# A change to a kernel

A Trainium2 kernel in raw Bass. Each change is traced through the code before it is run; then its result is given, and at the end why.

## The inputs

From the reference program:

~~~python
D_MODEL = 1024
BATCH = 1
SEQ = 256
DEPTH = 2
F32 = jnp.float32
EPS = 1e-6
MEM_LEN = 256
MAX_POS_OFFSET = 1024
SSM_WIDTH = 512
SSM_GROUP = 16
SSM_GROUPS = SSM_WIDTH // SSM_GROUP
SSM_STATE = 64
DT_MIN = 1e-3
DT_MAX = 1e-1
ATT_HEAD_DIM = 64
ATT_SLOTS = 4
DIL_PAIRS = ((128, 1), (512, 4), (2048, 16))
N_DIL = len(DIL_PAIRS)
ATT_HEADS = ATT_SLOTS * N_DIL
ATT_WIDTH = ATT_HEADS * ATT_HEAD_DIM
ATT_OUT = ATT_SLOTS * ATT_HEAD_DIM
BLOCK = 128
ROPE_THETA = 10000.0
X_HEADS = 4
X_HEAD_DIM = 128
X_WIDTH = X_HEADS * X_HEAD_DIM
N_BRANCH = 3
IN_COLS = SSM_WIDTH + 3 * ATT_WIDTH + X_WIDTH + N_BRANCH * D_MODEL
D_FF = 2816
N_EXPERTS = 8
TOP_K = 2
D_FF_EXPERT = 3584
N_DENSE = (DEPTH + 1) // 2
N_MOE = DEPTH // 2
kernel_name = 'hybrid_s5_dilated_memory_moe_block'
~~~

The reference program's inputs, by name, type and shape:

~~~text
x: float32 [1, 256, 1024]
mem: float32 [1, 256, 1024]
positions: int32 [1, 256]
norm_mix: float32 [2, 1024]
w_in: float32 [2, 1024, 6400]
ssm_a_re: float32 [2, 32, 64]
ssm_a_im: float32 [2, 32, 64]
ssm_log_dt: float32 [2, 32]
ssm_b_re: float32 [2, 32, 64, 16]
ssm_b_im: float32 [2, 32, 64, 16]
ssm_c_re: float32 [2, 32, 16, 64]
ssm_c_im: float32 [2, 32, 16, 64]
ssm_d: float32 [2, 512]
ssm_w_glu: float32 [2, 512, 1024]
w_ssm_out: float32 [2, 512, 1024]
att_q_norm: float32 [2, 64]
att_k_norm: float32 [2, 64]
w_att_out: float32 [2, 256, 1024]
norm_mem: float32 [2, 1024]
w_mem_kv: float32 [2, 1024, 1024]
mem_q_norm: float32 [2, 128]
mem_k_norm: float32 [2, 128]
w_mem_out: float32 [2, 512, 1024]
w_o: float32 [2, 1024, 1024]
norm_ffn: float32 [2, 1024]
ffn_w_gate: float32 [1, 1024, 2816]
ffn_w_up: float32 [1, 1024, 2816]
ffn_w_down: float32 [1, 2816, 1024]
moe_w_router: float32 [1, 1024, 8]
moe_w_gate: float32 [1, 8, 1024, 3584]
moe_w_up: float32 [1, 8, 1024, 3584]
moe_w_down: float32 [1, 8, 3584, 1024]
~~~

## The kernel

This version passes the check below. Parts that the changes do not touch are left out, as marked.

~~~python
import math
from contextlib import ExitStack
import numpy as np
import concourse.bass as bass
from concourse import mybir
F32 = mybir.dt.float32
F32R = mybir.dt.float32r
I32 = mybir.dt.int32
ALU = mybir.AluOpType
ACT = mybir.ActivationFunctionType
AX = mybir.AxisListType
P = 128
BANK = 512
# ... lines 14 to 21 left out
def decoder_trunk(nc, x_in, mem_in, positions, norm_mix, w_in, a_re, a_im, log_dt, b_re, b_im,
# ... lines 23 to 25 left out
    _, SEQ, D = x_in.shape
    MEM = mem_in.shape[1]
    L = norm_mix.shape[0]
    C = SEQ // P
    KD = D // P
    COLS = w_in.shape[2]
    GROUPS, STATE = a_re.shape[1:]
    GCH = b_re.shape[3]
    SSM = GROUPS * GCH
    KS = SSM // P
    NJ = GROUPS * STATE // P
    HD = g_q.shape[1]
# ... lines 38 to 41 left out
    HEADS = NG * SLOTS
    AW = HEADS * HD
    XD = g_mq.shape[1]
    XW = w_mem_kv.shape[2] // 2
    XH = XW // XD
    Q0, K0, V0, MQ0, GATE0 = SSM, SSM + AW, SSM + 2 * AW, SSM + 3 * AW, SSM + 3 * AW + XW
# ... lines 48 to 51 left out
    TILE = 2048
    KT = TILE // BANK
# ... lines 54 to 56 left out
    KV_TILES, IN_FULL = 4, COLS // BANK
# ... lines 58 to 66 left out
    def sem(name):
        if name not in sems:
            sems[name] = ctx.enter_context(nc.semaphore(name))
        return sems[name]
    def buffers(stack):
        return lambda name, shape, dt=F32: stack.enter_context(nc.sbuf_tensor(name, shape, dt))
    with ctx:
        sb = buffers(ctx)
        ps = ctx.enter_context(nc.psum_tensor("ps", [P, 8, BANK], F32))
# ... lines 76 to 81 left out
        hT = sb("hT", [P, KD, SEQ])
# ... lines 83 to 87 left out
        before = sb("before", [P, P])
# ... lines 89 to 98 left out
        dsk = sb("dsk", [P, L, KS])
# ... lines 100 to 107 left out
        uT = mb("uT", [P, KS, SEQ])
        gT = mb("gT", [P, KS, SEQ])
# ... lines 110 to 113 left out
        cT = mb("cT", [P, NJ, 2, 2 * GCH])
# ... lines 115 to 179 left out
        def flat(t):
            names = "abcd"[:len(t.shape) - 1]
            return t[:].rearrange(f"p {' '.join(names)} -> p ({' '.join(names)})")
# ... lines 183 to 192 left out
        soT = uT
        xT = "xT"
        oatt = z[:, :, Q0:Q0 + SLOTS * HD]
        oT = hT
        omem = z[:, :, MQ0:MQ0 + XW]
        omT = gT
        sig = z[:, :, K0:K0 + SSM]
        merged = h
        b_raw = z[:, 1, GATE0:GATE0 + 2 * NJ * GCH].rearrange("p (r j c) -> p r j c", r=2, j=NJ)
        b_bar = z[:, 1, GATE0 + 512:GATE0 + 512 + 2 * NJ * 2 * GCH].rearrange(
            "p (r j c) -> p r j c", r=2, j=NJ)
        b_tmp = z[:, 0, GATE0 + 1024:GATE0 + 1024 + NJ * GCH].rearrange("p (j c) -> p j c", j=NJ)
        b_tmp2 = z[:, 0, GATE0 + 1280:GATE0 + 1280 + NJ * GCH].rearrange("p (j c) -> p j c", j=NJ)
        sp16 = z[0:NJ, 0, GATE0 + 1536:GATE0 + 1536 + 12 * P].rearrange("j (i s) -> j i s", i=12)
        c_raw = z[:, 0, GATE0:GATE0 + 2 * 4 * P].rearrange("p (r q s) -> p r q s", r=2, q=4)
        def blocks(w, k0, k1, n0, n1):
            return w[k0 * P:k1 * P, n0:n1].rearrange("(k p) n -> p k n", p=P)
        def mix_tiles(l):
            t = [blocks(w_mem_kv[l], KT * i, KT * i + KT, BANK * n, BANK * n + BANK)
                 for n in range(2) for i in range(2)]
            t += [blocks(w_in[l], KT * i, KT * i + KT, BANK * n, BANK * n + BANK)
                  for n in range(IN_FULL) for i in range(2)]
            t += [blocks(w_in[l], 0, KD, IN_FULL * BANK, COLS)]
            t += [blocks(w_glu[l], 0, KT, BANK * n, BANK * n + BANK) for n in range(2)]
            t += [blocks(w_ssm_out[l], 0, KT, BANK * n, BANK * n + BANK) for n in range(2)]
            t += [blocks(w_att_out[l], 0, 2, 0, D)]
            t += [blocks(w_mem_out[l], 0, KT, BANK * n, BANK * n + BANK) for n in range(2)]
            t += [blocks(w_o[l], KT * i, KT * i + KT, BANK * n, BANK * n + BANK)
                  for n in range(2) for i in range(2)]
            assert len(t) == MIX_TILES
            return t
        full = [sem(f"tile_arrived_{r}") for r in range(R)]
        COL_TILES = 2 + IN_FULL + 1 + 2 + 1 + 3 * 2 + 2
        def tile_uses():
            uses, col, mid = [], 0, 0
            for count, per_column, others in ((KV_TILES, 2, 0), (2 * IN_FULL, 2, 0), (1, 1, 0), (2, 1, 0),
# ... lines 229 to 233 left out
                        uses.append(("middle_tiles_used", mid))
                    else:
                        col += 2 if per_column == 0.5 else 1
                        uses.append(("columns_done", col))
# ... lines 238 to 244 stand in the diff
            name, count = USES[i]
# ... lines 246 to 262 stand in the diff
            n = KD // 2 + l * sum(b for _, b in BATCHES)
            for key, b in BATCHES:
                n += b
                if key == name:
                    return n
        full_e = [sem(f"expert_tile_arrived_{r}") for r in range(RM)]
        params = sem("params_loaded")
        lparams = [sem(f"layer_params_loaded{l}") for l in range(L)]
# ... lines 271 to 275 left out
        def _(sp):
            def load(n, src, shift=0):
                if n >= R:
# ... lines 279 to 281 left out
                    else:
                        name, count = USES[i]
                        sp.wait_ge(sem(name), count + (0 if n < BASE[1] + R else {"columns_done": COL_TILES}.get(name, MIDDLE)))
# ... lines 285 to 291 left out
            for i, g in enumerate((norm_mix, norm_mem, norm_ffn)):
                for l in range(L):
                    if (i, l) != (1, 0):
                        sp.dma_start(gains[:, i, l, :], g[l].rearrange("(k p) -> p k", p=P)).then_inc(params, 16)
            for l in range(L):
                sp.dma_start(dsk[:, l, :], ssm_d[l].rearrange("(q p) -> p q", p=P)).then_inc(params, 16)
                sp.dma_start(gmq[:, l, 0:1], g_mq[l].rearrange("(p o) -> p o", o=1)).then_inc(params, 16)
                sp.dma_start(gmq[:, l, 1:2], g_mk[l].rearrange("(p o) -> p o", o=1)).then_inc(params, 16)
                sp.dma_start(gqk[:, l, 0, :], g_q[l:l + 1, :].to_broadcast([P, HD])).then_inc(params, 16)
                sp.dma_start(gqk[:, l, 1, :], g_k[l:l + 1, :].to_broadcast([P, HD])).then_inc(params, 16)
            sp.dma_start(pos_i[:], positions.rearrange("o (c p) -> p (o c)", p=P)).then_inc(sem("pos_loaded"), 16)
            for l in range(L):
# ... lines 304 to 323 left out
            sp.wait_ge(sem("slot_used"), L * (UNITS + 2))
            sp.wait_ge(sem("probsT_ready"), L * UNITS)
# ... lines 326 to 369 left out
        def _(pool):
            built = sem("pool_chain")
            n = [0]
            def chain(ins):
                n[0] += 1
                ins.then_inc(built, 1)
                pool.wait_ge(built, n[0])
# ... lines 377 to 399 left out
            for l in range(L):
# ... lines 401 to 408 left out
                rsqrt_mean(flat(rqk2), flat(rqk), HD, (sem("qk_squared"), l + 1), sem("qk_rs"))
                rsqrt_mean(flat(rm2), flat(rm), XD, (sem("mqk_squared"), l + 1), sem("mqk_rs"))
                rsqrt_mean(rs[:, 2:2 + C], ss[:, 2:2 + C], D, (sem("x_squared"), 2 * l + 2), sem("x_rs"))
        @block.tensor
        def _(pe):
# ... lines 414 to 434 left out
            acc = [0]
            split_tiles = [0]
            def part(n, i, tiles, lhs, k_tile, width=BANK):
                pair = 2 * (acc[0] % 2)
                if acc[0] >= 2 and i == 0:
                    pe.wait_ge(sem("columns_used"), acc[0] - 1)
                if lhs is xT:
                    m = split_tiles[0]
                    split_tiles[0] += 1
                    pe.wait_ge(sem("mixer_lo_ready"), m + 1)
                    w_hi = hi_m[:, m % 2, :].rearrange("p (k n) -> p k n", n=width)
                    w_lo = ring_lo[:, (n + i) % R, :].rearrange("p (k n) -> p k n", n=width)
                else:
                    w = tile(n + i, width)
                for c in range(C):
                    for k in range(k_tile):
                        kk = i * k_tile + k
                        o, t = ps[:, pair + c, 0:width], slice(c * P, (c + 1) * P)
                        first, end = kk == 0, kk == tiles * k_tile - 1
                        if lhs is xT:
                            last = split_product(o, xT_hi[:, kk, t], xT_lo[:, kk, t], w_hi[:, k, :], w_lo[:, k, :],
                                                 first, end)
                        else:
                            last = nc.tensor.matmul(o, lhs[:, kk, t], w[:, k, :], start=first, stop=end,
                                                    skip_group_check=True)
                if i < tiles - 1:
                    last.then_inc(sem("middle_tiles_used"), 1)
                else:
                    acc[0] += 1
                    last.then_inc(sem("columns_done"), 1)
            def columns(n, tiles, lhs, k_tile, width=BANK):
                for i in range(tiles):
                    part(n, i, tiles, lhs, k_tile, width)
            def mixer(l):
# ... lines 469 to 475 left out
                columns(n, 2, xT, KT)
                columns(n + 2, 2, xT, KT)
# ... lines 478 to 483 left out
                n_in = n
                columns(n, 2, hT, KT)
# ... lines 486 to 489 left out
                    batch([c_raw[:, r, q, :] for q in range(4)])
                pe.wait_ge(sem("columns_used"), acc[0])
                for q in range(0, KS, 2):
# ... lines 493 to 500 stand in the diff
                        j = 2 * v + i
                        o = 32 * (j % 4)
                        for r in range(2):
# ... lines 504 to 512 stand in the diff
                    for i in range(2):
                        j = 2 * v + i
# ... lines 515 to 523 stand in the diff
                    for i in range(0, HEADS // 2, 2):
                        o = Q0 + qk * AW + i * P
                        batch([z[:, c, o + d * P:o + (d + 1) * P] for d in range(2) for c in range(C)],
                              (sem("qk_ready"), l + 1))
# ... lines 528 to 570 left out
                for s in range(UNITS + 2):
                    if s >= 1:
                        pe.wait_ge(sem("slot_used"), (UNITS + 2) * l + s)
                    if 1 <= s <= UNITS:
                        pe.wait_ge(sem("probs_ready"), UNITS * l + s)
                    if s >= 2:
                        pe.wait_ge(sem("probsT_ready"), UNITS * l + s - 1)
                    if 1 <= s <= UNITS:
# ... lines 579 to 581 left out
                    if s < UNITS:
                        last = scores(s)
                    last.then_inc(sem("slot_done"), 1)
                    if s < len(FILL):
                        t, i = FILL[s]
                        if t == "glu":
                            if i == 0:
                                pe.wait_ge(sem("gelu_ready"), l + 1)
                            part(n_in + 2 * IN_FULL + 1 + i, 0, 1, gT, KS)
                        elif t == "transposes":
                            pe.wait_ge(sem("columns_used"), acc[0])
                            pair = 2 * (acc[0] % 2)
                            for q in range(KS):
                                for c in range(C):
                                    col = (q % 2 * C + c) * P
                                    last = nc.tensor.transpose(ps[:, pair + q // 2, col:col + P],
# ... lines 598 to 607 stand in the diff
                            part(n_in + 2 * t, 0, 1, xT, KD, 256)
                        else:
                            part(n_in + 2 * t, i, 2, xT, KT)
                n = n_in + 2 * IN_FULL + 5
                pe.wait_ge(sem("slot_used"), (UNITS + 2) * (l + 1))
# ... lines 613 to 618 stand in the diff
                        for t in range(2):
                            columns(n, 1, lhs, KS)
                            n += 1
                    else:
                        w = tile(n, D)
                        for half in range(2):
                            pair = 2 * (acc[0] % 2)
                            pe.wait_ge(sem("columns_used"), acc[0] - 1)
                            for c in range(C):
                                for k in range(2):
                                    last = nc.tensor.matmul(ps[:, pair + c, :], lhs[:, k, c * P:(c + 1) * P],
                                                            w[:, k, half * BANK:(half + 1) * BANK],
                                                            start=k == 0, stop=k == 1)
                            acc[0] += 1
# ... lines 633 to 638 left out
                columns(n, 2, xT, KT)
                columns(n + 2, 2, xT, KT)
# ... lines 641 to 647 left out
            def dense():
# ... lines 649 to 656 left out
                def act_transposes(f):
                    pe.wait_ge(sem("act_ready"), f)
                    for j in range(2):
                        for c in range(C):
                            last = nc.tensor.transpose(ps[:, 2, j * SEQ + c * P:j * SEQ + (c + 1) * P],
# ... lines 662 to 797 left out
        def _(act):
            emptied = [0]
            cols = [0]
# ... lines 801 to 824 left out
            def take_columns(dst):
                act.wait_ge(sem("columns_done"), cols[0] + 1)
                pair = 2 * (cols[0] % 2)
                last = nc.scalar.activation(dst, ps[:, pair:pair + 2, 0:dst.shape[2]], ACT.Copy)
                cols[0] += 1
                last.then_inc(sem("columns_used"), 1)
# ... lines 831 to 848 left out
            def mixer(l):
# ... lines 850 to 852 left out
                if l == 0:
# ... lines 854 to 870 left out
                    act.wait_ge(params, 16 * (3 * L - 1 + 5 * L))
# ... lines 872 to 879 left out
                nc.scalar.activation(sp16[:, 5, :], sp16[:, 9, :], ACT.Sin, scale=-1.0, bias=half_pi[0:NJ, :])
# ... lines 881 to 886 left out
                take_columns(kv[:, :, 0:BANK])
                take_columns(kv[:, :, BANK:2 * BANK])
                from_batch(lambda b: [(spT[:, 0:6, :], b[:, 0:6 * NJ].rearrange("p (i j) -> p i j", i=6), 1.0)])
                for q in range(0, KD, 2):
                    from_batch(pairs(hT, q, lambda k: gains[:, 0, l, k:k + 1]))
                take_columns(z[:, :, 0:BANK])
                for r in range(2):
                    from_batch(lambda b: [(bT[:, :, r, :], b.rearrange("p (q s) -> p q s", q=4), 1.0)])
                for r in range(2):
                    def moves(b):
                        v = b.rearrange("p (j g c) -> p j g c", g=2, c=GCH)
                        return [(cT[g * STATE:(g + 1) * STATE, :, r, g * GCH:(g + 1) * GCH],
# ... lines 899 to 902 left out
                for q in range(0, KS, 2):
                    from_batch(pairs(uT, q))
                act.wait_ge(sem("phase_ready"), l + 1)
                nc.scalar.activation(flat(sintab), flat(sintab), ACT.Sin, scale=TWO_PI)
                nc.scalar.activation(flat(costab), flat(costab), ACT.Sin, scale=-TWO_PI,
                                     bias=half_pi[:]).then_inc(sem("rotation_ready"), 1)
                take_columns(z[:, :, BANK:2 * BANK])
                def head_squares(src, o, dim, heads, sums, scrap):
                    act.wait_ge(sem("columns_used"), cols[0])
                    for c in range(C):
                        for hd in range(heads):
# ... lines 914 to 920 stand in the diff
                            last = head_squares(z, Q0 + i * AW, HD, HEADS,
                                                lambda c, hd: rqk[:, c, i * HEADS + hd:i * HEADS + hd + 1],
                                                lambda c, hd: hi_m[:, c, (i * HEADS + hd) * HD:(i * HEADS + hd + 1) * HD])
                            if i == 1:
                                last.then_inc(sem("qk_squared"), 1)
                    for i, (src, o) in enumerate(((z, MQ0), (kv, 0))):
                        if n == SQUARES_AT[2 + i]:
                            last = head_squares(src, o, XD, XH, lambda c, hd: rm[:, i, c, hd:hd + 1],
# ... lines 929 to 937 stand in the diff
                weights_high(l, 2)
                for qk in range(2):
                    for i in range(0, HEADS // 2, 2):
# ... lines 941 to 944 left out
                for s in range(UNITS + 2):
                    if 1 <= s <= UNITS:
                        w = (4 if s > ATT_UNITS else NG * ((s - 1) // SLOTS + 1)) * P
                        act.wait_ge(sem("slot_done"), (UNITS + 2) * l + s + 1)
                        nc.scalar.activation(pT[:, 0:w], flat_banks(6, 2)[:, 0:w], ACT.Copy).then_inc(
                            sem("probsT_ready"), 1)
                    if s < ATT_UNITS:
                        w = NG * (s // SLOTS + 1) * P
                        act.wait_ge(sem("max_ready"), UNITS * l + s + 1)
# ... lines 954 to 956 left out
                    elif s < UNITS:
                        c, hd = (s - ATT_UNITS) // 2, (s - ATT_UNITS) % 2 * 2
                        act.wait_ge(sem("max_ready"), UNITS * l + s + 1)
# ... lines 960 to 967 left out
                    if s < len(FILL):
                        t, i = FILL[s]
                        if t == "glu" and i == 1:
                            act.wait_ge(sem("columns_done"), cols[0] + 2)
                            pair = 2 * ((cols[0] + 1) % 2)
                            nc.scalar.activation(sig, ps[:, pair:pair + 2, :], ACT.Sigmoid).then_inc(
                                sem("glu_gate_ready"), 1)
                            act.wait_ge(sem("columns_used"), cols[0])
                            for c in range(C):
                                last = nc.scalar.activation(z[:, c, GATE0:GATE0 + D], z[:, c, GATE0:GATE0 + D],
                                                            ACT.Sigmoid)
                            last.then_inc(sem("ssm_gate_ready"), 1)
                            cols[0] += 2
                        elif t == "transposes":
                            act.wait_ge(sem("columns_done"), cols[0] + 1)
                            pair = 2 * (cols[0] % 2)
# ... lines 984 to 991 stand in the diff
                            take_columns(z[:, :, t * BANK:(t + 1) * BANK])
                for c in range(C):
                    last = nc.scalar.activation(z[:, c, GATE0 + D:COLS], z[:, c, GATE0 + D:COLS], ACT.Sigmoid)
                last.then_inc(sem("gates_ready"), 1)
# ... lines 996 to 1002 stand in the diff
                    b = ps[:, 4 + emptied[0] % 4, :]
                    nc.scalar.activation(xT_hi[:, q:q + 2, :], b.rearrange("p (k t) -> p k t", k=2),
                                         ACT.Copy).then_inc(sem("xT_hi_ready"), 1)
                    emptied[0] += 1
                weights_high(l, 2)
                cols[0] += 2
                act.wait_ge(sem("columns_used"), COL_TILES * (l + 1))
# ... lines 1010 to 1017 left out
            def dense():
# ... lines 1019 to 1024 left out
                for q in range(0, KD, 2):
                    def moves(b):
                        return [(hT_hi[:, q + i, :], b[:, i * SEQ:(i + 1) * SEQ], gains[:, 2, 0, q + i:q + i + 1])
# ... lines 1028 to 1066 left out
            def experts():
                def split(c, M, s, turn):
                    hi_part(ring_e[:, c % RM, :], (full_e[c % RM], 16 * (turn + 1)), M, s)
                act.wait_ge(sem("h_ready"), 2 * L + 1)
# ... lines 1071 to 1137 left out
        def _(dve):
# ... lines 1139 to 1141 left out
            def chain(ins):
                n[0] += 1
                ins.then_inc(done, 1)
                dve.wait_ge(done, n[0])
# ... lines 1146 to 1154 left out
            def weights_low(l, count=1):
                for _ in range(count):
# ... lines 1157 to 1160 left out
                    V.tensor_tensor(ring_lo[:, n % R, :], ring[:, n % R, :], hi_m[:, m % 2, :].bitcast(F32),
                                    ALU.subtract).then_inc(sem("mixer_lo_ready"), 1)
            operands = [0]
            def operand_low(batch):
                for q in range(0, KD, 2):
# ... lines 1166 to 1168 left out
                    V.tensor_tensor(xT_lo[:, q:q + 2, :], b.rearrange("p (k t) -> p k t", k=2),
                                    xT_hi[:, q:q + 2, :].bitcast(F32), ALU.subtract).then_inc(
# ... lines 1171 to 1206 left out
            def ssm_setup(l):
# ... lines 1208 to 1232 left out
                chain(V.tensor_tensor(s[:, 3, :], s[:, 3, :], s[:, 7, :], ALU.subtract))
                V.tensor_tensor(s[:, 0, :], s[:, 0, :], s[:, 0, :], ALU.mult)
                chain(V.tensor_tensor(s[:, 1, :], s[:, 1, :], s[:, 1, :], ALU.mult))
                chain(V.tensor_tensor(s[:, 0, :], s[:, 0, :], s[:, 1, :], ALU.add))
# ... lines 1237 to 1244 left out
                V.memset(cT[:], 0.0).then_inc(sem("cT_zero"), 1)
                dve.wait_ge(sem("transposed_used"), batches_to(l, "ssm"))
                f_re, f_im = spread(spT[:, 4, :], 2, GCH), spread(spT[:, 5, :], 2, GCH)
                for r, (p, q, op) in enumerate(((f_re, f_im, ALU.subtract), (f_im, f_re, ALU.add))):
# ... lines 1249 to 1258 left out
                for j in range(NJ):
                    last = V.tensor_scalar(costab[:, j, :], ramp[:], spT[:, 2, j:j + 1], ROUND, ALU.mult, ALU.add)
                chain(last)
                chain(V.tensor_scalar(flat(costab), flat(costab), ROUND, None, ALU.subtract))
                for j in range(NJ):
                    last = V.scalar_tensor_tensor(out=sintab[:, j, :], in0=ramp[:], scalar=spT[:, 3, j:j + 1],
                                                  in1=costab[:, j, :], op0=ALU.mult, op1=ALU.subtract)
                V.tensor_tensor(spT[:, 6, :], spT[:, 2, :], spT[:, 3, :], ALU.subtract)
                chain(last)
                chain(V.memset(stat[:, 0, 3:4], 0.0))
                for j in range(NJ):
                    last = V.scalar_tensor_tensor(out=sintab[:, j, :], in0=ramp[:], scalar=spT[:, 6, j:j + 1],
                                                  in1=sintab[:, j, :], op0=ALU.mult, op1=ALU.add)
                chain(last)
                chain(V.tensor_scalar(flat(sintab), flat(sintab), 0.4999999, -0.4999999, ALU.min, ALU.max))
                V.scalar_tensor_tensor(out=flat(costab), in0=flat(sintab), scalar=-1.0, in1=flat(sintab),
                                       op0=ALU.mult, op1=ALU.max).then_inc(sem("phase_ready"), 1)
            def ssm(l):
                dve.wait_ge(sem("rotation_ready"), l + 1)
                for v in range(NJ // 2):
# ... lines 1279 to 1311 stand in the diff
                for qk in range(2):
                    for r in range(2):
                        for half in range(2):
                            g = gqk[:, l, qk, half * 32:(half + 1) * 32]
                            last = V.tensor_tensor(rgain[:, qk, r, :, half * 32:(half + 1) * 32], rope[:, r],
                                                   spread(g, 1, C), ALU.mult)
                chain(last)
                dve.wait_ge(sem("columns_used"), COL_TILES * l + 2 + SSM_COLS - 1)
                qk = z[:, :, Q0:Q0 + 2 * AW]
                by_head = qk.rearrange("p c (h d) -> p c h d", d=HD)
                mq = z[:, :, MQ0:MQ0 + XW]
                mk = kv[:, :, 0:XW]
                for t, r in ((t1, 0), (t2, 1)):
                    for i in range(2):
                        for c in range(C):
                            w = slice(i * AW, (i + 1) * AW)
                            last = V.tensor_tensor(t[:, c, w].rearrange("p (h d) -> p h d", d=HD),
                                                   qk[:, c, w].rearrange("p (h d) -> p h d", d=HD),
                                                   spread(rgain[:, i, r, c, :], 1, HEADS), ALU.mult)
                chain(last)
                a = t1[:].rearrange("p c (h d) -> p c h d", d=HD)
                b = t2[:].rearrange("p c (h d) -> p c h d", d=HD)
                lo_, hi_ = slice(0, HD // 2), slice(HD // 2, HD)
                V.tensor_tensor(by_head[:, :, :, lo_], a[:, :, :, lo_], b[:, :, :, hi_], ALU.subtract)
                chain(V.tensor_tensor(by_head[:, :, :, hi_], b[:, :, :, lo_], a[:, :, :, hi_], ALU.add))
                dve.wait_ge(sem("qk_rs"), l + 1)
                V.tensor_tensor(by_head, by_head, spread(rqk2[:], 3, HD), ALU.mult).then_inc(sem("qk_ready"), 1)
                dve.wait_ge(sem("mqk_rs"), l + 1)
                for i, t in enumerate((mq, mk)):
# ... lines 1341 to 1345 left out
                V.tensor_tensor(xT_lo[:], hT[:], xT_hi[:].bitcast(F32), ALU.subtract).then_inc(
                    sem("input_lo_ready"), 1)
                weights_low(l)
            def attention(l):
# ... lines 1350 to 1362 left out
                for s in range(UNITS + 2):
                    dve.wait_ge(sem("slot_done"), (UNITS + 2) * l + s + 1)
                    if s >= 2:
                        last = take(s - 2)
                    if s < ATT_UNITS:
                        c = s // SLOTS
                        w = NG * (c + 1) * P
                        if s >= 2:
                            dve.wait_ge(sem("probs_ready"), UNITS * l + s - 1)
                        last = V.scalar_tensor_tensor(
                            out=sc[:, s % 2, 0:w], in0=ps[:, 4:6, :].rearrange("p b n -> p (b n)")[:, 0:w],
                            scalar=-HD ** -0.5, in1=mask[:, c * NG * P:c * NG * P + w], op0=ALU.mult, op1=ALU.subtract)
                        last.then_inc(sem("slot_used"), 1)
                        dve.wait_ge(sem("slot_used"), (UNITS + 2) * l + s + 1)
                        V.tensor_reduce(stat[:, s, 0:1], sc[:, s % 2, 0:w], AX.X, ALU.min).then_inc(sem("max_ready"), 1)
                    elif s < UNITS:
# ... lines 1379 to 1382 left out
                        dve.wait_ge(sem("slot_used"), (UNITS + 2) * l + s + 1)
# ... lines 1384 to 1387 left out
                    if s <= AHEAD:
                        weights_low(l)
                    if s == GLU_AT:
# ... lines 1391 to 1400 stand in the diff
                last = V.tensor_tensor(sout, ps[:, pair:pair + 2, :], sig, ALU.mult)
                last.then_inc(sem("columns_used"), 2)
                cols[0] += 2
            cols = [0]
            CT = 2 + IN_FULL + 1
            def gated(b, half, l):
                dve.wait_ge(sem("columns_done"), cols[0] + 1)
                pair = 2 * (cols[0] % 2)
                o = slice(half * BANK, (half + 1) * BANK)
                g = z[:, :, GATE0 + b * D + half * BANK:GATE0 + b * D + (half + 1) * BANK]
                if b == 0:
                    V.tensor_tensor(merged[:, :, o], ps[:, pair:pair + 2, :], g, ALU.mult).then_inc(
                        sem("columns_used"), 1)
                else:
                    V.tensor_tensor(g, ps[:, pair:pair + 2, :], g, ALU.mult).then_inc(sem("columns_used"), 1)
                dve.wait_ge(sem("columns_used"), cols[0] + 1)
                cols[0] += 1
                if b > 0:
                    last = V.tensor_tensor(merged[:, :, o], merged[:, :, o], g, ALU.add)
                    if b == 2 and half == 1:
                        last.then_inc(sem("merged_ready"), 1)
# ... lines 1422 to 1427 stand in the diff
                        weights_low(l)
                    for half in range(2):
                        gated(b, half, l)
                operand_low(batches_to(l, "mem_out"))
                weights_low(l, 3)
                for half in range(2):
                    dve.wait_ge(sem("columns_done"), cols[0] + 1)
                    pair = 2 * (cols[0] % 2)
                    o = slice(half * BANK, (half + 1) * BANK)
                    last = V.tensor_tensor(x[:, :, o], ps[:, pair:pair + 2, :], x[:, :, o], ALU.add)
                    last.then_inc(sem("columns_used"), 1)
                    cols[0] += 1
                dve.wait_ge(sem("x_rs"), 2 * l + 2)
                scale_rows(h, x, 2).then_inc(sem("h_ready"), 1)
            def lo_part(src, m, shift):
                dve.wait_ge(sem("hi_ready"), m + 1 + shift)
                last = V.tensor_tensor(lo[:, m % H, :], src, hi[:, m % H, :].bitcast(F32), ALU.subtract)
                last.then_inc(sem("lo_ready"), 1)
            def act_low(a):
                dve.wait_ge(sem("aT_hi_ready"), a)
                V.tensor_tensor(aT_lo[:], ps[:, 2, :], aT_hi[:].bitcast(F32), ALU.subtract).then_inc(
# ... lines 1449 to 1453 left out
            def dense():
# ... lines 1455 to 1458 left out
                for q in range(0, KD, 2):
                    dve.wait_ge(sem("hT_hi_ready"), q // 2 + 1)
                    for i in range(2):
                        b = ps[:, 4 + (batches_to(0, "merged") + q // 2) % 4, i * SEQ:(i + 1) * SEQ]
                        last = V.scalar_tensor_tensor(out=hT_lo[:, q + i, :], in0=b, scalar=gains[:, 2, 0, q + i:q + i + 1],
                                                      in1=hT_hi[:, q + i, :].bitcast(F32), op0=ALU.mult,
                                                      op1=ALU.subtract)
# ... lines 1466 to 1489 left out
            def route():
# ... lines 1491 to 1512 left out
                V.tensor_tensor(lg[:], lg[:], spread(rstat[:, 0:2], 2, NE), ALU.subtract).then_inc(
# ... lines 1514 to 1528 left out
            def experts():
# ... lines 1530 to 1539 left out
                def gathered_low(count):
                    dve.wait_ge(sem("xe_hi_ready"), count)
                    V.tensor_tensor(xe_lo[:], xe[:], xe_hi[:].bitcast(F32), ALU.subtract).then_inc(
# ... lines 1543 to 1545 left out
                def add_rows(e_here, e):
                    dve.wait_ge(sem("added"), 4 * e + 1)
                    for c in range(C):
                        for half in range(2):
# ... lines 1550 to 1552 left out
                            V.scalar_tensor_tensor(x[:, c, o], ps[:, ADD_BANKS[i], :],
                                                   gate[:, c, bass.ds(e_here, 1)], x[:, c, o], ALU.mult,
                                                   ALU.add).then_inc(sem("added"), 1)
                def expert(e_here, e, gathers, first_one, last_one):
# ... lines 1557 to 1591 left out
                    V.tensor_tensor(y_lo[:], ps[:, 4:6, :].rearrange("p b n -> p (b n)"), y_hi[:].bitcast(F32),
                                    ALU.subtract).then_inc(sem("y_ready"), 1)
# ... lines 1594 to 1611 left out
                with dve.If(busiest > P):
                    V.tensor_scalar(slot_of[:], slot_of[:], float(P), None, ALU.subtract).then_inc(sem("slots_moved"), 1)
# ... lines 1614 to 1648 left out
~~~

## The check

Each version is built for the chip and then run in the instruction-level simulator with its race detector on. The run must end, and the outputs must be finite and agree with the reference within bounds. A version can fail by a data race, a semaphore race, a deadlock, NaN or inf, wrong values, a read of memory that it has not written, or a refusal by the build. The simulator fills memory that was never written with NaN and refuses most reads of bytes that still belong to an earlier tile.

## Change 1, to the kernel above

~~~diff
--- before.py
+++ after.py
@@ -238,7 +238,7 @@
             assert col == COL_TILES and len(uses) == MIX_TILES
             return uses, mid
         USES, MIDDLE = tile_uses()
-        SSM_COLS_ = 2 + sum((2, 1) * (NJ // 4)) // 2
+        SSM_COLS_ = 2 + NJ // 2 // 2
         SPLIT = [*range(KV_TILES), *range(KV_TILES + 2 * (SSM_COLS_ + 1) + 1, KV_TILES + 2 * IN_FULL + 1),
                  *range(MIX_TILES - 4, MIX_TILES)]
         def mixer_use(l, i):
@@ -246,17 +246,16 @@
             return sem(name), count + l * {"columns_done": COL_TILES}.get(name, MIDDLE)
         ATT_UNITS = C * SLOTS
         UNITS = ATT_UNITS + C * XH // 2
-        VISIT_PARTS = (2, 1) * (NJ // 4)
-        SSM_COLS = 2 + sum(VISIT_PARTS) // 2
-        wa, wb, wv, wp = [z[:, i // 2, SSM_COLS * BANK + i % 2 * 4 * SEQ:SSM_COLS * BANK + (i % 2 + 1) * 4 * SEQ]
-                          .rearrange("p (i r t) -> p i r t", i=2, r=2) for i in range(4)]
+        SSM_COLS = SSM_COLS_
+        wa, wb, wp, *wv = [z[:, i // 3, SSM_COLS * BANK + i % 3 * 4 * SEQ:SSM_COLS * BANK + (i % 3 + 1) * 4 * SEQ]
+                           .rearrange("p (i r t) -> p i r t", i=2, r=2) for i in range(5)]
         SQUARES_AT = (3, 4, 6, 5)
         assert Q0 + AW <= 4 * BANK and Q0 + 2 * AW <= 5 * BANK and MQ0 + XW <= 7 * BANK
         FILL = [(t, i) for t in range(SSM_COLS + 1, IN_FULL) for i in range(2)][1:] + [(IN_FULL, 0), ("glu", 0), ("glu", 1)]
         AHEAD = len(FILL) - 2 - 2
         GLU_AT = len(FILL)
-        FILL += [("none", 0), ("transposes", 0), ("branch", 0), ("branch", 1)]
-        assert (SSM_COLS - 1) * BANK >= GATE0 and len(FILL) <= UNITS
+        FILL += [("none", 0), ("transposes", 0)]
+        assert (SSM_COLS + 1) * BANK >= GATE0 and len(FILL) == UNITS + 2
         BATCHES = (("ssm", 1), ("h", KD // 2), ("b", 2), ("c", 2), ("u", KS // 2), ("qk", HEADS // 2), ("mem_qk", XH),
                    ("att_out", 1), ("mem_out", XH // 2), ("merged", KD // 2), ("ffn", KD // 2))
         def batches_to(l, name):
@@ -493,8 +492,7 @@
                     batch([z[:, c, (q + i) * P:(q + i + 1) * P] for i in range(2) for c in range(C)])
                 columns(n + 2, 2, hT, KT)
                 pe.wait_ge(sem("transposed_used"), tr[0])
-                parts = [(t, i) for t in range(2, SSM_COLS) for i in range(2)]
-                for v in range(NJ // 2):
+                def rotated_input(v):
                     if v > 0:
                         pe.wait_ge(sem("bu_used"), NJ // 2 * l + v)
                     for i in range(2):
@@ -504,9 +502,7 @@
                             last = nc.tensor.matmul(ps[:, 4 + i, r * SEQ:(r + 1) * SEQ], bT[o:o + 32, j // 4, r, :],
                                                     uT[o:o + 32, j // 4, :], start=True, stop=True)
                     last.then_inc(sem("bu_done"), 1)
-                    for _ in range(VISIT_PARTS[v]):
-                        t, i = parts.pop(0)
-                        part(n_in + 2 * t, i, 2, hT, KT)
+                def state_output(v):
                     pe.wait_ge(sem("states_ready"), NJ // 2 * l + v + 1)
                     if v >= 4 and v % 2 == 0:
                         pe.wait_ge(sem("y_used"), KS * l + v // 2 - 1)
@@ -515,9 +511,15 @@
                         o = 32 * (j % 4)
                         for r in range(2):
                             last = nc.tensor.matmul(ps[o:o + 32, 6, (j // 4 % 2) * SEQ:(j // 4 % 2 + 1) * SEQ],
-                                                    cT[:, j, r, :], wv[:, i, r, :], start=r == 0, stop=r == 1,
+                                                    cT[:, j, r, :], wv[v % 2][:, i, r, :], start=r == 0, stop=r == 1,
                                                     skip_group_check=True)
                     last.then_inc(sem("y_done"), 1)
+                rotated_input(0)
+                for v in range(NJ // 2):
+                    if v + 1 < NJ // 2:
+                        rotated_input(v + 1)
+                    part(n_in + 2 * (2 + v // 2), v % 2, 2, hT, KT)
+                    state_output(v)
                 columns(n_in + 2 * SSM_COLS, 2, hT, KT)
                 part(n_in + 2 * (SSM_COLS + 1), 0, 2, hT, KT)
                 for qk in range(2):
@@ -598,10 +600,6 @@
                                                                sout[:, c, q * P:(q + 1) * P], ident[:])
                             acc[0] += 1
                             last.then_inc(sem("columns_done"), 1)
-                        elif t == "branch":
-                            if i == 0:
-                                pe.wait_ge(sem("columns_used"), acc[0])
-                            part(n_in + 2 * IN_FULL + 3 + i, 0, 1, soT, KS)
                         elif t == "none":
                             pass
                         elif t == IN_FULL:
@@ -613,6 +611,9 @@
                 batch([oatt[:, c, i * P:(i + 1) * P] for i in range(2) for c in range(C)])
                 for q in range(0, XH, 2):
                     batch([omem[:, c, (q + i) * P:(q + i + 1) * P] for i in range(2) for c in range(C)])
+                pe.wait_ge(sem("columns_used"), acc[0])
+                for i in range(2):
+                    part(n_in + 2 * IN_FULL + 3 + i, 0, 1, soT, KS)
                 pe.wait_ge(sem("transposed_used"), tr[0])
                 for lhs, tiles in ((oT, 1), (omT, 2)):
                     if tiles == 2:
@@ -914,7 +915,10 @@
                             last = nc.scalar.activation(scrap(c, hd), src[:, c, o + hd * dim:o + (hd + 1) * dim],
                                                         ACT.Square, accum_out=sums(c, hd))
                     return last
-                for n in range(2, SSM_COLS):
+                for n in range(2, SSM_COLS + 1):
+                    if n == SSM_COLS:
+                        act.wait_ge(sem("y_used"), KS * (l + 1))
+                        nc.scalar.activation(flat(gT), flat(gT), ACT.Gelu_apprx_tanh).then_inc(sem("gelu_ready"), 1)
                     take_columns(z[:, :, n * BANK:(n + 1) * BANK])
                     for i in range(2):
                         if n == SQUARES_AT[i]:
@@ -929,9 +933,6 @@
                                                 lambda c, hd: xT_hi[:, XH * i + hd, c * XD:(c + 1) * XD])
                             if i == 0:
                                 last.then_inc(sem("mqk_squared"), 1)
-                act.wait_ge(sem("y_used"), KS * (l + 1))
-                nc.scalar.activation(flat(gT), flat(gT), ACT.Gelu_apprx_tanh).then_inc(sem("gelu_ready"), 1)
-                take_columns(z[:, :, SSM_COLS * BANK:(SSM_COLS + 1) * BANK])
                 act.wait_ge(sem("qk_squared"), l + 1)
                 act.wait_ge(sem("mqk_squared"), l + 1)
                 nc.scalar.activation(flat(xT_hi), flat(hT), ACT.Copy).then_inc(sem("input_hi_ready"), 1)
@@ -984,8 +985,6 @@
                             nc.scalar.activation(flat(soT), flat_banks(pair, 2), ACT.Copy).then_inc(
                                 sem("columns_used"), 1)
                             cols[0] += 1
-                        elif t == "branch":
-                            cols[0] += 1
                         elif t == IN_FULL:
                             take_columns(z[:, :, IN_FULL * BANK:COLS])
                         elif t not in ("glu", "none") and i == 1:
@@ -996,7 +995,7 @@
                 from_batch(pairs(oT, 0))
                 for q in range(0, XH, 2):
                     from_batch(pairs(omT, q))
-                cols[0] += 4
+                cols[0] += 6
                 weights_high(l, 2)
                 for q in range(0, KD, 2):
                     act.wait_ge(sem("transposed"), emptied[0] + 1)
@@ -1279,33 +1278,39 @@
                     j = 2 * v
                     cos, sin = costab[:, j:j + 2, :], sintab[:, j:j + 2, :]
                     bu = ps[:, 4:6, :].rearrange("p j (r t) -> p j r t", r=2)
+                    if v > 0:
+                        dve.wait_ge(sem("states_ready"), NJ // 2 * l + v)
                     dve.wait_ge(sem("bu_done"), NJ // 2 * l + v + 1)
                     V.tensor_tensor(wa[:], bu, spread(cos, 2, 2), ALU.mult)
                     V.tensor_tensor(wb[:, :, 0, :], bu[:, :, 1, :], sin, ALU.mult)
                     last = V.tensor_tensor(wb[:, :, 1, :], bu[:, :, 0, :], sin, ALU.mult)
                     last.then_inc(sem("bu_used"), 1)
                     dve.wait_ge(sem("bu_used"), NJ // 2 * l + v + 1)
-                    V.tensor_tensor(wv[:, :, 0, :], wa[:, :, 0, :], wb[:, :, 0, :], ALU.add)
-                    chain(V.tensor_tensor(wv[:, :, 1, :], wa[:, :, 1, :], wb[:, :, 1, :], ALU.subtract))
+                    w = wv[v % 2]
+                    if v >= 2:
+                        dve.wait_ge(sem("y_done"), NJ // 2 * l + v - 1)
+                    V.tensor_tensor(w[:, :, 0, :], wa[:, :, 0, :], wb[:, :, 0, :], ALU.add)
+                    chain(V.tensor_tensor(w[:, :, 1, :], wa[:, :, 1, :], wb[:, :, 1, :], ALU.subtract))
                     for i in range(2):
                         for r in range(2):
                             last = V.tensor_tensor_scan(wp[:, i, r, :], spT[:, 0, j + i:j + i + 1].to_broadcast([P, SEQ]),
-                                                        wv[:, i, r, :], 0.0, ALU.mult, ALU.add)
+                                                        w[:, i, r, :], 0.0, ALU.mult, ALU.add)
                     chain(last)
                     V.tensor_tensor(wa[:], wp[:], spread(cos, 2, 2), ALU.mult)
                     chain(V.tensor_tensor(wb[:], wp[:], spread(sin, 2, 2), ALU.mult))
-                    V.tensor_tensor(wv[:, :, 0, :], wa[:, :, 0, :], wb[:, :, 1, :], ALU.subtract)
-                    V.tensor_tensor(wv[:, :, 1, :], wa[:, :, 1, :], wb[:, :, 0, :], ALU.add).then_inc(
+                    V.tensor_tensor(w[:, :, 0, :], wa[:, :, 0, :], wb[:, :, 1, :], ALU.subtract)
+                    V.tensor_tensor(w[:, :, 1, :], wa[:, :, 1, :], wb[:, :, 0, :], ALU.add).then_inc(
                         sem("states_ready"), 1)
-                    if v % 2 == 1:
-                        q = v // 2
-                        dve.wait_ge(sem("y_done"), NJ // 2 * l + v + 1)
-                        if q == 0:
-                            dve.wait_ge(params, 16 * (3 * L - 1 + 5 * L))
-                        last = V.scalar_tensor_tensor(out=gT[:, q, :], in0=uT[:, q, :], scalar=dsk[:, l, q:q + 1],
-                                                      in1=ps[:, 6, q % 2 * SEQ:(q % 2 + 1) * SEQ], op0=ALU.mult,
-                                                      op1=ALU.add)
-                        last.then_inc(sem("y_used"), 1)
+                    if v >= 2 and v % 2 == 0:
+                        skip_path(l, v // 2 - 1)
+                skip_path(l, KS - 1)
+            def skip_path(l, q):
+                dve.wait_ge(sem("y_done"), NJ // 2 * l + 2 * q + 2)
+                if q == 0:
+                    dve.wait_ge(params, 16 * (3 * L - 1 + 5 * L))
+                V.scalar_tensor_tensor(out=gT[:, q, :], in0=uT[:, q, :], scalar=dsk[:, l, q:q + 1],
+                                       in1=ps[:, 6, q % 2 * SEQ:(q % 2 + 1) * SEQ], op0=ALU.mult,
+                                       op1=ALU.add).then_inc(sem("y_used"), 1)
             def attention_inputs(l):
                 if l == 0:
                     dve.wait_ge(sem("rope_ready"), 1)
@@ -1391,10 +1396,6 @@
                         glu(l)
                     elif s >= 1 and s <= len(FILL) and FILL[s - 1][0] == "transposes":
                         cols[0] += 1
-                    elif s >= 1 and s <= len(FILL) and FILL[s - 1][0] == "branch":
-                        if FILL[s - 1][1] == 0:
-                            dve.wait_ge(sem("ssm_gate_ready"), l + 1)
-                        gated(0, FILL[s - 1][1], l)
             def glu(l):
                 dve.wait_ge(sem("glu_gate_ready"), l + 1)
                 pair = 2 * (cols[0] % 2)
@@ -1422,6 +1423,10 @@
                     else:
                         chain(last)
             def merge(l):
+                cols[0] += 1
+                dve.wait_ge(sem("ssm_gate_ready"), l + 1)
+                for half in range(2):
+                    gated(0, half, l)
                 dve.wait_ge(sem("gates_ready"), l + 1)
                 for b in range(1, 3):
                     if b == 2:
~~~

### Trace

**Step 1. The hunks in order.**
- Constants: `SSM_COLS_` and `SSM_COLS` become `2 + NJ // 2 // 2`, and `VISIT_PARTS` goes. The scratch is now `wa, wb, wp` and two `wv`, carved from `z`. `FILL` loses "branch", and the asserts change.
- PE: each visit is split into `rotated_input` (banks 4, 5) and `state_output` (bank 6). Input v+1 runs ahead of output v.
- PE slots: the "branch" parts move behind the slot loop, after a `columns_used` wait.
- ACT: gelu moves before the take of column `SSM_COLS`. The "branch" count goes and `cols[0] += 6`.
- DVE `ssm`: a `states_ready` wait, `w = wv[v % 2]`, a `y_done` wait, and `skip_path` one pair late.
- DVE attention and merge: `gated(0, ...)` moves to `merge`.

**Step 2. Constants.** GROUPS is 32 and STATE 64, so NJ = 16 and there are 8 visits. `SSM_COLS` was 2 + 12 // 2 = 8 and is now 6. COLS = 512 + 2304 + 512 + 3072 = 6400, IN_FULL = 12, GATE0 = 3328. FILL: t = 7..11 gives 10 parts, less 1 is 9, plus 3 is 12, so AHEAD = 8 and GLU_AT = 12. Two more make 14. UNITS = 8 + 4 = 12, so `len(FILL) == UNITS + 2` holds, and 7 * 512 = 3584 >= 3328 holds.

**Step 3. Scratch in `z`.** Half c=0 holds wa, wb, wp at 3072..6144, and c=1 holds both wv at 3072..5120. Columns 2..5 end at 3072, so takes during the visits miss them. Column 6 covers 3072..3584. Does its take overwrite live scratch? ACT first runs `act.wait_ge(sem("y_used"), KS * (l + 1))`, whose last increment follows every DVE visit and the last `y_done`. That take is ordered. The setup views (`b_raw`, `b_bar`, `c_raw`, `sp16`) share this area, but the PE batches and `phase_ready` precede `rotation_ready`, on which `ssm` waits.

**Step 4. Split tiles.** SPLIT's middle range is 19..28, ten tiles. PE takes nine xT parts plus the 256-wide one, ten. DVE's `weights_low` runs once before attention and for s = 0..8, ten. ACT's calls inside the slots are in left-out lines; two come before them.

**Step 5. PE and DVE visits: deadlock?** `rotated_input(0)`, `rotated_input(1)` (waits `bu_used` 1), part, `state_output(0)` (waits `states_ready` 1). DVE visit 0 needs only `bu_done` 1. DVE visit 2 waits `y_done` 1, which PE reaches in `state_output(0)`. `state_output(4)` waits `y_used` 1, given by `skip_path(l, 0)` at the end of DVE visit 2. `state_output(6)` waits `y_used` 2, given at the end of visit 4. The visits advance without a cycle.

**Step 6. `wv` reuse.** Visit v writes `wv[v % 2]` after `y_done` reaches v - 1, which is the completion of `state_output(v-2)`, the last reader. `wa`, `wb` rewrites wait for `states_ready` v. Both buffers are covered.

**Step 7. Bank 6.** `state_output` writes `ps[o:o + 32, 6, (j // 4 % 2) * SEQ : ...]`; `skip_path` reads `ps[:, 6, q % 2 * SEQ : ...]`. Each half is 256 fp32, so both halves lie in the one 2 KiB bank. Who keeps PE off bank 6 while DVE reads it?

Before the change, DVE visit 1 read bank 6 after `y_done` 2, and only then went on to visit 2 and its `states_ready` 3. PE could not begin output 2 before that read.

Now take DVE visit 2. The second `w` write increments `states_ready` to 3, then `skip_path(l, 0)` follows: it waits `y_done` 2 (already possible) and reads bank 6, columns 0..255, all 128 partitions. PE's `state_output(2)` waits `states_ready` 3. The guard `if v >= 4 and v % 2 == 0` is false at v = 2. It then writes bank 6 for j = 4, 5: o = 0 and 32, columns 256..511. Nothing orders the write with the read; the same increment frees both. They meet in quadrants 0 and 1 of bank 6.

Could a later wait save other visits? `state_output(4)` waits `y_used` 1, which is `skip_path(0)`. `skip_path(1)` comes after `states_ready` 5 on DVE, the same value that releases output 4. At v = 6 it is output 6 against `skip_path(2)`. Output 3 also has no `y_used` wait, though DVE visit 3 is ordered after `skip_path(0)` through `states_ready` 4. So three overlaps occur per layer.

Different columns do not help. The Trainium skill's page "PSUM — Partial Sum Buffer" says a TensorE write and a VectorE read in one bank and quadrant collide even at disjoint columns, and that software must guard by bank and quadrant.

**Step 8. q/k squares against rotation.** `attention_inputs` waits `columns_used` at `2 + SSM_COLS - 1`, now 7 instead of 9. Seven means two kv takes and columns 0..4, so the take of n = 4 is done. ACT runs `head_squares(z, Q0 + i * AW, ...)` for i = 1 after that take, as `SQUARES_AT[1]` is 4. It reads `z` 1280..2048. DVE writes `by_head` (512..2048) before `dve.wait_ge(sem("qk_rs"), l + 1)`. Does another path order them? DVE's last PE waits are `y_done` 8; PE in column 5 waited only `columns_used` 6. `rope_ready` concerns an earlier ACT instruction. No printed wait covers the K squares. With 9, the take of n = 6 came behind them on ACT's FIFO queue. This is a second unordered pair. By duration the squares may usually finish first, since two more visits and the `t1`/`t2` products precede the write.

**Step 9. Slots and merge.** PE `glu` parts sit at s = 10, 11, DVE `glu` at s = 12, transposes at s = 13. PE waits `columns_used` there, released by DVE at s = 12. ACT copies into `soT` and increments `columns_used`; PE waits for `acc[0]` before the ssm_out parts. DVE's `cols[0] += 1` in `merge` matches the transposes, and ACT's 6 is 2 + 2 + 2. Tile order is unchanged. These counts agree.

**Step 10. Weighing.** The build has nothing printed against it, and counts and waits close without a deadlock. The earliest fault is bank 6 at visit 2 of layer 0: a PE write and a DVE read released by one increment. PE may come slightly late because of its part matmuls, but no semaphore orders the pair, and it recurs at visits 4 and 6. The K squares pair comes later. A race report on PSUM bank 6 is forecast.

Verdict before the run: it fails with a data race (chance of passing: 5 in 100).

### Result

The version failed with a data race.

~~~text
PsumBankConflict: PSUM bank conflict (core 0): PE WRITE(ps) and the earlier DVE READ(ps) both use PSUM bank 6, partitions 0-31, and nothing orders them: the earlier instruction is DVE instruction #167 and engine PE is only synchronized with DVE instructions through #166.
Prior Instruction I-6415 : DVE TensorScalarPtr wait:S[params_loaded]>=240 out=[dt.float32@gT_set:[[1024, 128], [1, 256]]] in=[dt.float32@uT_set:[[1024, 128], [1, 256]], dt.float32@dsk_set:[[8, 128], [1, 1]], dt.float32@ps_set+3072:[[4096, 128], [1, 256]]] op0=AluOpType.mult reverse0=False op1=AluOpType.add reverse1=False apply_transpose=False is_tensor_scalar_addr=False is_scalar_tensor_tensor=True is_tensor_tensor_scan=False negate_second_output=False  update:S[y_used]++1
Current Instruction I-1124 :  PE Matmult wait:S[states_ready]>=3 out=[dt.float32@ps_set+3328:[[4096, 32], [1, 256]]] in=[dt.float32@z_set+9472:[[12800, 128], [1, 256]], dt.float32@cT_set+256:[[1024, 128], [1, 32]]] start_tensor_calc=True stop_tensor_calc=False tile_size=(128, 32) tile_position=(0, 0) 
~~~

## Trying a fix

Step 7 found this fault: the PE write at `ps_set+3328`, released by `states_ready` >= 3, meets DVE #167, the `skip_path` read at 3072 in bank 6; PE knows DVE only through #166. Outputs 2, 4 and 6 need `y_used` 1, 2 and 3. Step 8's K squares need their ordering back too.

~~~diff
--- before.py
+++ after.py
@@ -505,6 +505,6 @@
                 def state_output(v):
                     pe.wait_ge(sem("states_ready"), NJ // 2 * l + v + 1)
-                    if v >= 4 and v % 2 == 0:
-                        pe.wait_ge(sem("y_used"), KS * l + v // 2 - 1)
+                    if v >= 2 and v % 2 == 0:
+                        pe.wait_ge(sem("y_used"), KS * l + v // 2)
                     for i in range(2):
                         j = 2 * v + i
@@ -1322,5 +1322,5 @@
                                                    spread(g, 1, C), ALU.mult)
                 chain(last)
-                dve.wait_ge(sem("columns_used"), COL_TILES * l + 2 + SSM_COLS - 1)
+                dve.wait_ge(sem("columns_used"), COL_TILES * l + 2 + SSM_COLS + 1)
                 qk = z[:, :, Q0:Q0 + 2 * AW]
                 by_head = qk.rearrange("p c (h d) -> p c h d", d=HD)
~~~

`skip_path(0)` needs only `y_done` 2, so output 2 can wait for it without a cycle, and outputs 4 and 6 follow the same pattern. Count 9 places the rotation after the take of column 6, which follows both q/k squares on ACT; that take needs only finished visits. The remaining risk lies in left-out lines, such as the slot fills and aliases of the longer `FILL`. A pass is likelier than not. Chance of passing: 82 in 100.

The patched version passed the check.

The pass confirms both hunks together: no bank or SBUF race is reported, and the added wait closes no cycle. It was not run on a chip. The guard cures the bank fault and keeps the early inputs; it gives up the PE write beside `skip_path`'s read. Count 9 also holds the rotation products behind gelu; 8 would do for the K squares. "needs only `y_done` 2" omits `params` 240; "needs only finished visits" omits column 6's `columns_done`.

## Why change 1 failed

The deciding rule is in the Trainium skill's "PSUM — Partial Sum Buffer": different engines must be ordered per bank and quadrant, even at disjoint columns. In the passing kernel the read closed visit 1 in DVE's program, ahead of the increment for which output 2 waits.

A run on a chip could go wrong: the page reports `PSUM_COLLISION` and wrong read data for such overlaps. Whether these two instructions would overlap in time was not run.

The trace in hindsight. The forecast was right, and step 7 decided it with the exact pair.

Step 1 says that gelu moves before the take of column `SSM_COLS`. By that name it stood directly before the take already; what moved is the column, from 8 to 6, and the squares taken at n = 6 now follow gelu instead of preceding it.

One statement about the race is also false. Step 7 says "the same increment frees both" and step 10 "released by one increment". Of the two, `states_ready` 3 releases only PE. The read waits for `y_done` 2 and `params` 240, and merely follows that increment in DVE's program.

Three counts hold on recount: ten split tiles, three overlaps per layer, and the wait value 7 against the earlier 9.

Step 8's second fault, K squares read by ACT against the `by_head` write, was not reported by the failing run, so no run tested it alone. The patched version restores the wait value 9 there. Step 4 left ACT's slot calls to unseen lines.

To carry over. When a PSUM read is moved behind the increment that releases another engine's next write, recheck the ordering for the whole bank and quadrant, not for the columns, at each trip of the loop: here the guard skipped output 2 and waited for a count one too low at outputs 4 and 6.
